# A change to a kernel

A Trainium2 kernel in Tile. Each change is traced through the code before it is run; then its result is given, and at the end why.

## The inputs

From the reference program:

~~~python
D_MODEL = 1024
BATCH = 1
SEQ = 1024
DEPTH = 1
CHUNK = 64
EPS = 1e-6
GDN_HEADS = 4
GDN_DK = 128
GDN_DV = 128
GDN_CONV = 4
ATT_HEADS = 8
ATT_DH = 64
ATT_BAND = 9
REL_CLIP = 128
D_FF = 2816
FFN_CONV = 3
KEY_A = GDN_HEADS * GDN_DK
VAL_A = GDN_HEADS * GDN_DV
WIDTH_B = ATT_HEADS * ATT_DH
IN_SIZES = (KEY_A, KEY_A, VAL_A, VAL_A, GDN_HEADS, GDN_HEADS,
            WIDTH_B, WIDTH_B, WIDTH_B, D_MODEL, D_MODEL)
IN_SPLITS = tuple(sum(IN_SIZES[:i + 1]) for i in range(len(IN_SIZES) - 1))
D_IN = sum(IN_SIZES)
CONV_A = 2 * KEY_A + VAL_A
kernel_name = "hybrid_gdn_bandattn_convffn"
_drawn_inputs = setup_inputs
def setup_inputs(seed: int = 0) -> dict:
    key = jax.random.key(seed)
    ks = jax.random.split(key, 20)
    f32 = jnp.float32
    nrm = lambda k, shape, s: jax.random.normal(k, shape, f32) * s
    gain = lambda k, shape: 1.0 + 0.02 * jax.random.normal(k, shape, f32)
    dt = jnp.exp(jax.random.uniform(ks[4], (DEPTH, GDN_HEADS), f32, np.log(1e-3), np.log(1e-1)))
    return {
        "x": nrm(ks[0], (BATCH, SEQ, D_MODEL), 1.0),
        "norm_mix_w": gain(ks[1], (DEPTH, D_MODEL)),
        "w_in": nrm(ks[2], (DEPTH, D_MODEL, D_IN), D_MODEL ** -0.5),
        "conv_qkv_w": nrm(ks[3], (DEPTH, GDN_CONV, CONV_A), GDN_CONV ** -0.5),
        "a_log": jnp.log(jax.random.uniform(ks[5], (DEPTH, GDN_HEADS), f32, 1.0, 16.0)),
        "dt_bias": dt + jnp.log(-jnp.expm1(-dt)),
        "gdn_norm_w": gain(ks[6], (DEPTH, GDN_DV)),
        "w_branch_a": nrm(ks[7], (DEPTH, VAL_A, D_MODEL), VAL_A ** -0.5),
        "w_branch_b": nrm(ks[8], (DEPTH, WIDTH_B, D_MODEL), WIDTH_B ** -0.5),
        "rel_bias": nrm(ks[9], (DEPTH, ATT_HEADS, 2 * REL_CLIP + 1), 0.5),
        "w_out": nrm(ks[10], (DEPTH, D_MODEL, D_MODEL), D_MODEL ** -0.5),
        "norm_ffn_w": gain(ks[11], (DEPTH, D_MODEL)),
        "w_up": nrm(ks[12], (DEPTH, D_MODEL, 2 * D_FF), D_MODEL ** -0.5),
        "conv_ffn_w": nrm(ks[13], (DEPTH, FFN_CONV, 2 * D_FF), FFN_CONV ** -0.5),
        "conv_ffn_b": nrm(ks[14], (DEPTH, 2 * D_FF), 0.02),
        "w_down": nrm(ks[15], (DEPTH, D_FF, D_MODEL), D_FF ** -0.5),
        "norm_final_w": gain(ks[16], (D_MODEL,)),
    }
def setup_inputs(seed=0):
    import zlib
    import numpy as np
    out = dict(_drawn_inputs(seed))
    spreads = {}
    factors = {'norm_mix_w': 4.481,
     'gdn_norm_w': 7.719,
     'norm_ffn_w': 13.458,
     'conv_ffn_b': 13.927,
     'norm_final_w': 8.202,
     'rel_bias': 3.069}
    for name, (base, spread) in spreads.items():
        noise = np.random.default_rng([zlib.crc32(name.encode()), seed]).standard_normal(out[name].shape)
        drawn = base * np.exp(spread * noise) if base else spread * noise
        out[name] = __import__('jax').numpy.asarray(drawn.astype(out[name].dtype))
    for name, factor in factors.items():
        out[name] = (out[name] * factor).astype(out[name].dtype)
    return out
~~~

## The kernel

This version passes the check below. Parts that the changes do not touch are left out, as marked.

~~~python
import itertools
import concourse.bass as bass
import concourse.tile as tile
from concourse import bass_utils, mybir
from concourse._compat import with_exitstack
from contextlib import ExitStack
F32 = mybir.dt.float32
F32R = mybir.dt.float32r
BF16 = mybir.dt.bfloat16
AF = mybir.ActivationFunctionType
ALU = mybir.AluOpType
AX = mybir.AxisListType
PSUM = bass.MemoryType.PSUM
DRAM = bass.MemoryType.DRAM
P = 128
D = 1024
KT = D // P
T = 1024
NT = T // P
HN = 512
# ... lines 21 to 25 left out
EPS = 1e-6
# ... lines 27 to 41 left out
def hybrid_kernel(ctx: ExitStack, tc: tile.TileContext, a):
    nc = tc.nc
    last = {}
    def mm(*args, **kw):
        last["mm"] = nc.tensor.matmul(*args, **kw).ins
    def behind(key="mm"):
        return tc.issue_after(last[key])
    cst = ctx.enter_context(tc.tile_pool(name="cst", bufs=1))
    wst = ctx.enter_context(tc.tile_pool(name="wst", bufs=2))
    sml = ctx.enter_context(tc.tile_pool(name="sml", bufs=8))
    stg = ctx.enter_context(tc.tile_pool(name="stg", bufs=2))
    bigx = ExitStack()
    big = bigx.enter_context(tc.tile_pool(name="big", bufs=1))
    dp = ctx.enter_context(tc.tile_pool(name="dp", bufs=1, space=DRAM))
    BH = big.tile([P, KT, T], F32R, name="BH")
    BL = big.tile([P, KT, T], F32R, name="BL")
    ident = cst.tile([P, P], F32, name="ident")
    mhalf = cst.tile([P, 24], F32, name="mhalf")
    nc.vector.memset(mhalf, -0.5)
    def rsqrt(out, in_):
        n = in_.shape[-1]
        nc.gpsimd.tensor_tensor(out=out, in0=in_, in1=mhalf[:, 0:n], op=ALU.pow)
    def split(src, hi, lo, eng=None):
        nc.scalar.copy(hi, src)
# ... lines 66 to 79 left out
    def proj_into(ps, w, xh, xl, nk, e):
        wh, wl = w
        s = slice(e * HN, (e + 1) * HN)
        for k in range(nk):
            mm(ps[:, s], wh[:, k, :], xh[:, k, s], start=k == 0, stop=False)
            mm(ps[:, s], wh[:, k, :], xl[:, k, s], start=False, stop=False)
            mm(ps[:, s], wl[:, k, :], xh[:, k, s], start=False, stop=k == nk - 1)
    def proj(pool, w, xh, xl, nk):
        wh, wl = w
        ps = pool.tile([P, T], F32, tag="mm", name="psproj")
        for k in range(nk):
            for w_, x_, st, sp in ((wh, xh, k == 0, False), (wh, xl, False, False), (wl, xh, False, k == nk - 1)):
                for e in range(2):
                    s = slice(e * HN, (e + 1) * HN)
                    mm(ps[:, s], w_[:, k, :], x_[:, k, s], start=st, stop=sp)
# ... lines 95 to 99 left out
    def proj_half(w, xh, xl, nk, e, ps=None):
        wh, wl = w
        if ps is None:
            ps = psP.tile([P, HN], F32, tag="p", name="psph")
        s = slice(e * HN, (e + 1) * HN)
        for k in range(nk):
            mm(ps, wh[:, k, :], xs(xh, k, s), start=k == 0, stop=False)
            mm(ps, wh[:, k, :], xs(xl, k, s), start=False, stop=False)
            mm(ps, wl[:, k, :], xs(xh, k, s), start=False, stop=k == nk - 1)
            if side:
                with behind():
                    side.pop(0)()
            if k in at:
                at.pop(k)()
        return ps, s
    def norm_tile(t, xt, wb, pool, psum, tag):
        junk = pool.tile([P, D], F32, tag="nh", name="junk")
        ssq = sml.tile([P, 1], F32, tag="ssq", name="ssq")
        nc.scalar.activation(junk, xt, AF.Square, accum_out=ssq)
        ms = sml.tile([P, 1], F32, tag="ms", name="ms")
        nc.vector.tensor_scalar(out=ms, in0=ssq, scalar1=1.0 / D, scalar2=EPS, op0=ALU.mult, op1=ALU.add)
        rs = sml.tile([P, 1], F32, tag="rs", name="rs")
        rsqrt(rs, ms)
        ht = pool.tile([P, D], F32, tag="nh", name="ht")
        nc.vector.scalar_tensor_tensor(out=ht, in0=xt, scalar=rs, in1=wb, op0=ALU.mult, op1=ALU.mult)
        s = slice(t * P, (t + 1) * P)
        for e in range(2):
            ps = psum.tile([P, HN], F32, tag=tag, name="pst")
            for i in range(4):
                k = 4 * e + i
                nc.tensor.transpose(out=ps[:, i * P:(i + 1) * P], in_=ht[:, k * P:(k + 1) * P], identity=ident)
            pv = ps.rearrange("p (k t) -> p k t", t=P)
            ks = slice(4 * e, 4 * e + 4)
            nc.scalar.copy(BH[:, ks, s], pv)
            nc.vector.tensor_tensor(out=BL[:, ks, s], in0=pv, in1=BH.bitcast(F32)[:, ks, s], op=ALU.subtract)
    psx = ExitStack()
    psP = psx.enter_context(tc.tile_pool(name="psP", bufs=2, space=PSUM))
    psy = ExitStack()
    psa = psy.enter_context(tc.tile_pool(name="psa", bufs=3, space=PSUM))
    psc = psy.enter_context(tc.tile_pool(name="psc", bufs=3, space=PSUM))
    dO = dp.tile([GH, P, T], F32, name="dO")
    dG = dp.tile([2 * KT, P, T], F32, name="dG")
    def gate(i):
        w = load_w(a["w_tiles"][4 * GH + 12 + i])
        gt = stg.tile([P, T], F32, tag="gt", name="gt")
        for e in range(2):
            ps, s = proj_half(w, BH, BL, KT, e)
            nc.vector.tensor_mul(gt[:, s], ps, rb[:, s])
# ... lines 148 to 152 left out
    gates = itertools.chain.from_iterable(gate(i) for i in range(2 * KT))
    def weave(main, fill, n_main, n_fill):
        done = 0
        for i, _ in enumerate(main):
            while done * n_main < (i + 1) * n_fill:
                next(fill, None)
                done += 1
        for _ in fill:
# ... lines 161 to 163 left out
    gp = gx.enter_context(tc.tile_pool(name="gp", bufs=1, reuse_waits="tile"))
    gc = gx.enter_context(tc.tile_pool(name="gc", bufs=1, reuse_waits="tile"))
    gd = gx.enter_context(tc.tile_pool(name="gd", bufs=2, space=DRAM))
    warm = gp.tile([P, HN], BF16, tag="O", name="warm")
    nc.vector.memset(warm, 0.0)
    psw = psc.tile([P, HN], F32, tag="c", name="pswarm")
    for _ in range(WARM):
        mm(psw, warm[:, 0:P], warm, start=True, stop=True)
    ones2 = gc.tile([P, P], F32, name="ones2")
    nc.vector.memset(ones2, 1.0)
    prm = gc.tile([P, 129], F32, name="prm")
    nc.sync.dma_start(prm, a["prm"])
    nw = prm[:, 49:57]
    rb = cst.tile([P, T], F32, name="rb")
    ws = []
    def first_x(e, step, weights={}):
        s = slice(e * HN, (e + 1) * HN)
        for q in range(2):
            xT = gp.tile([P, 4, HN], F32, tag="WQ", name="xT", bufs=3)
            for j in range(4):
                k = 4 * q + j
                if j % step == 0:
                    nc.sync.dma_start(xT[:, j:j + step, :],
                                      a["xT"][k * P:(k + step) * P, s].rearrange("(k p) t -> p k t", p=P))
                for w_, k0, k1 in weights.get(k, ()):
                    first_w(w_, slice(k0, k1))
                nc.scalar.activation(BH[:, k, s], xT[:, j, :], AF.Copy, scale=nw[:, k:k + 1])
# ... lines 191 to 212 stand in the diff
    def first_w(w_, k):
        wraw, whi, wlo, src = ws[w_]
        nc.sync.dma_start(wraw[:, k], a["w_tiles"][src][:, k])
        split(wraw[:, k], whi[:, k], wlo[:, k], nc.vector)
    first_x(0, 1, {0: ((0, 0, 2), (1, 0, 2), (2, 0, 2)), 2: ((0, 2, 4), (1, 2, 4), (2, 2, 4)),
# ... lines 218 to 224 stand in the diff
    nc.vector.tensor_copy(wba2[:, :, 0:8], wba)
    nc.vector.tensor_tensor(out=wba2[:, :, 8:16], in0=wba, in1=wba2.bitcast(F32)[:, :, 0:8], op=ALU.subtract)
    cw = prm[:, 0:48].rearrange("p (t j) -> p t j", j=4)
    nc.vector.tensor_scalar_mul(prm[:, 0:49], prm[:, 0:49], 0.5)
    gnw = prm[:, 48:49]
    dtb = prm[:, 57:61]
    nea = prm[:, 61:65]
# ... lines 232 to 238 stand in the diff
    chA, chB = cm[:, 384:512], cm[:, 512:640]
    cn = gc.tile([P, 384], F32, name="cn")
# ... lines 241 to 254 stand in the diff
        psg = psa.tile([P, HN], F32, tag="a", name="psbat")
        for p in range(NT):
            mm(psg[:, p * 8:(p + 1) * 8], baf[0:32, p * P:(p + 1) * P], fold, start=True, stop=True)
        bav = psg[:, 0:64].rearrange("p (n c) -> p n c", c=8)
        beta = gc.tile([P, NT, GH], F32, name="beta")
        nc.scalar.activation(beta, bav[:, :, 0:GH], AF.Exp, scale=-1.0)
        nc.vector.tensor_scalar_add(beta, beta, 1.0)
        nc.vector.reciprocal(beta, beta)
        tt = gc.tile([P, NT, GH], F32, name="tt")
        nc.vector.tensor_tensor(out=tt, in0=bav[:, :, GH:8], in1=dtb.unsqueeze(1).broadcast_to([P, NT, GH]), op=ALU.add)
        mx = gc.tile([P, NT, GH], F32, name="mx")
        nc.vector.tensor_scalar_max(mx, tt, 0.0)
        na = gc.tile([P, NT, GH], F32, name="na")
        nc.vector.scalar_tensor_tensor(out=na, in0=mx, scalar=-2.0, in1=tt, op0=ALU.mult, op1=ALU.add)
        y = gc.tile([P, NT, GH], F32, name="y")
        nc.scalar.activation(y, na, AF.Exp)
        u1 = gc.tile([P, NT, GH], F32, name="u1")
        nc.vector.tensor_scalar_add(u1, y, 1.0)
        lnu = gc.tile([P, NT, GH], F32, name="lnu")
        nc.scalar.activation(lnu, u1, AF.Ln)
        dl = gc.tile([P, NT, GH], F32, name="dl")
        nc.vector.scalar_tensor_tensor(out=dl, in0=u1, scalar=-1.0, in1=y, op0=ALU.add, op1=ALU.subtract)
        ru = gc.tile([P, NT, GH], F32, name="ru")
# ... lines 278 to 282 left out
        nc.vector.tensor_tensor(out=g, in0=lnu, in1=nea.unsqueeze(1).broadcast_to([P, NT, GH]), op=ALU.mult)
# ... lines 284 to 287 left out
        nc.scalar.copy(mleR, mle)
        mgtR = gc.tile([P, P], F32R, name="mgtR")
        nc.scalar.copy(mgtR, mgt)
        psd = psa.tile([P, HN], F32, tag="a", name="psdec")
# ... lines 292 to 305 left out
    for i in range(2):
        t_ = gp.tile([P, NT, P], F32, name=f"ptA{i}")
        ptA.append(t_)
    for i in range(1):
        t_ = gp.tile([P, NT, P], F32, name=f"zt{i}")
        zts.append(t_)
    Kds = []
    for i in range(2):
        t_ = gp.tile([P, NT, 2, P], F32, name=f"Kd{i}")
        Kds.append(t_)
    def bc3(ap, n):
        return ap.unsqueeze(2).broadcast_to([P, NT, n])
    def conv_silu(ti, out, w=None, ps0=None):
        w = w or load_w(a["w_tiles"][ti])
        tail = sml.tile([P, 4], F32, tag="tail", name="tail")
        for e in range(2):
            ps, s = ps0(e) if ps0 else proj_half(w, BH, BL, KT, e)
# ... lines 323 to 327 left out
            nc.vector.tensor_mul(u[:, 4:], ps, rb[:, s])
# ... lines 329 to 332 left out
            for j in (1, 2, 3):
                nc.vector.scalar_tensor_tensor(out=acc, in0=u[:, 4 - j:4 - j + HN], scalar=cw[:, ti, 3 - j:4 - j],
                                               in1=acc, op0=ALU.mult, op1=ALU.add)
# ... lines 336 to 341 left out
            nc.vector.scalar_tensor_tensor(out=o, in0=th, scalar=1.0, in1=acc, op0=ALU.add, op1=ALU.mult)
            yield
    def gdn_qkv(h, w=(None, None, None), ps0=(None, None, None)):
        WQ = gp.tile([P, NT, 256], F32, tag="WQ", name="WQ", bufs=3)
        kf = gw.tile([P, T], F32, tag="kf", name="kf")
        vf = gw.tile([P, T], F32, tag="vf", name="vf")
# ... lines 348 to 351 left out
    def gdn_prep(c):
# ... lines 353 to 356 left out
        for m_, n_ in zip(m64, ("gs", "gi")):
# ... lines 358 to 360 left out
            en.tensor_tensor(out=gh, in0=m_, in1=bc3(ghi.bitcast(F32)[:, :, h], CH), op=ALU.mult)
            en.tensor_tensor(out=gl, in0=m_, in1=bc3(glo.bitcast(F32)[:, :, h], CH), op=ALU.mult)
            gms.append((gh.rearrange("p n j -> p (n j)"), gl.rearrange("p n j -> p (n j)")))
# ... lines 364 to 373 left out
        for e in range(2):
            psk = psa.tile([P, HN], F32, tag="a", name="psk")
            for i in range(4):
                p = 4 * e + i
                nc.tensor.transpose(out=psk[:, i * P:(i + 1) * P], in_=kf[:, p * P:(p + 1) * P], identity=ident)
            pks.append(psk.rearrange("p (n d) -> p n d", d=P))
            nc.scalar.copy(nKs[:, 4 * e:4 * e + 4, :], pks[e])
            for i in range(4):
                nc.scalar.activation(jk, nKs[:, 4 * e + i, :], AF.Square, accum_out=ssk[:, 4 * e + i:4 * e + i + 1])
        nc.gpsimd.tensor_scalar_add(ssk, ssk, EPS)
        rsqrt(rk, ssk)
# ... lines 385 to 388 left out
    def gdn_prep2(c):
        h, WQ, kf, vf, nKs, Vs, nks, bv, nb, gms, m64 = (c[n] for n in ("h", "WQ", "kf", "vf", "nKs", "Vs", "nks", "bv", "nb", "gms", "m64"))
        for e in range(2):
            psv = psa.tile([P, HN], F32, tag="a", name="psv")
            for i in range(4):
                p = 4 * e + i
                nc.tensor.transpose(out=psv[:, i * P:(i + 1) * P], in_=vf[:, p * P:(p + 1) * P], identity=ident)
            nc.scalar.copy(Vs[:, 4 * e:4 * e + 4, :], psv.rearrange("p (n d) -> p n d", d=P))
        psd = psa.tile([P, HN], F32, tag="a", name="psd")
        mm(psd, mleR, gms[0][0], start=True, stop=False)
        mm(psd, mleR, gms[0][1], start=False, stop=True)
# ... lines 400 to 402 left out
        nc.gpsimd.tensor_tensor(out=mb, in0=ngt64.unsqueeze(1).broadcast_to([P, NT, CH]), in1=bc3(nb, CH), op=ALU.mult)
        psd2 = psa.tile([P, HN], F32, tag="a", name="psd2")
        mm(psd2, mgtR, gms[1][0], start=True, stop=False)
        mm(psd2, mgtR, gms[1][1], start=False, stop=True)
        decT = gp.tile([P, NT, CH], F32, tag="decT", name="decT")
        last["exp"] = nc.scalar.activation(decT.rearrange("p n j -> p (n j)"), psd2, AF.Exp).ins
        nc.vector.tensor_tensor(out=decT, in0=decT, in1=m64[1], op=ALU.mult)
        psG = psa.tile([P, HN], F32, tag="a", name="psG")
# ... lines 411 to 415 left out
        nc.vector.tensor_tensor(out=nL, in0=psG.rearrange("p (n j) -> p n j", j=CH), in1=decb, op=ALU.mult)
        nc.gpsimd.tensor_tensor(out=nL, in0=nL, in1=mb, op=ALU.mult)
# ... lines 418 to 424 left out
        psQ = psa.tile([P, HN], F32, tag="a", name="psQ")
# ... lines 426 to 430 left out
        with behind("exp"):
            for p in range(NT):
                for e in range(2):
                    r = slice(e * CH, (e + 1) * CH)
# ... lines 435 to 438 left out
        for e in range(2):
            r = slice(e * CH, (e + 1) * CH)
            nc.vector.tensor_tensor(out=pt[r, :, (1 - e) * CH:(2 - e) * CH],
                                    in0=psQ[r].rearrange("p (n j) -> p n j", j=CH), in1=decT[r], op=ALU.mult)
        c["pt"] = pt
    def gdn_solve_start(c):
        Zt = gp.tile([P, 8, 32], F32, tag="Zt", name="Zt")
        tmp = gp.tile([P, 8, 32], F32, tag="tmp", name="tmp")
        nc.vector.tensor_copy(tmp, E8)
        nc.vector.tensor_copy(Zt[:, :, 0:1], E8[:, :, 0:1])
        c.update(Zt=Zt, tmp=tmp)
        solve_step(c, 1)
    def solve_step(c, i):
        Zt, tmp, Lr = c["Zt"], c["tmp"], c["Lr"]
        nc.vector.tensor_tensor(out=tmp[:, :, 0:i], in0=Zt[:, :, 0:i],
                                in1=Lr[:, i:i + 1, 0:i].broadcast_to([P, 8, i]), op=ALU.mult)
        nc.vector.tensor_reduce(out=Zt[:, :, i:i + 1], in_=tmp[:, :, 0:i + 1], axis=AX.X, op=ALU.add)
    def gdn_solve(c):
        for i in range(2, 32):
            solve_step(c, i)
        Zt = c["Zt"]
        dZ = gd.tile([4, NT, 32, 32], F32, tag="dZ", name="dZ")
        nc.sync.dma_start(bass.AP(tensor=dZ.tensor, offset=dZ.offset, ap=[[256, P], [1, 256]]),
                          Zt.rearrange("p a c -> p (a c)"))
        zt = zts[0]
        for b in (1, 3, 0, 2):
            r = slice(b * 32, (b + 1) * 32)
            nc.sync.dma_start(zt[r, :, r], dZ[b].rearrange("n a c -> a n c"))
    def gdn_apply(c):
        nL, zt = c["nL"], zts[0]
        Z11 = gp.tile([P, NT, 32], F32, tag="Z11", name="Z11")
        psx1 = psa.tile([P, HN], F32, tag="a", name="psB1")
        B1 = gp.tile([P, NT, 32], F32, tag="B1", name="B1")
        psx2 = psa.tile([P, HN], F32, tag="a", name="psZ21")
        rr = [(slice(e * CH, e * CH + 32), slice(e * CH + 32, (e + 1) * CH)) for e in range(2)]
        for r0, r1 in rr:
            nc.vector.transpose(out=Z11[r0], in_=zt[r0, :, r0])
# ... lines 476 to 478 left out
        for r0, r1 in rr:
            nc.scalar.copy(B1[r0].rearrange("p n j -> p (n j)"), psx1[r0, 0:256])
        for p in range(NT):
            for r0, r1 in rr:
                mm(psx2[r0, p * 32:(p + 1) * 32], Z11[r0, p, :], B1[r0, p, :], start=True, stop=True)
        for r0, r1 in rr:
            nc.scalar.copy(zt[r0, :, r1], psx2[r0, 0:256].rearrange("p (n j) -> p n j", j=32))
        WQ, nKs, Vs = c["WQ"], c["nKs"], c["Vs"]
        U = gp.tile([P, NT, P], F32, tag="U", name="U")
        for q in range(2):
            n = slice(4 * q, 4 * q + 4)
            psW = psa.tile([P, HN], F32, tag="a", name="psW")
# ... lines 491 to 493 left out
            for e in range(2):
                nc.scalar.copy(WQ[:, n, e * 192:e * 192 + CH], w4[:, :, e, :])
            psU = psa.tile([P, HN], F32, tag="a", name="psU")
            for i in range(4):
                mm(psU[:, i * P:(i + 1) * P], zt[:, 4 * q + i, :], Vs[:, 4 * q + i, :], start=True, stop=True)
            nc.scalar.copy(U[:, n, :], psU.rearrange("p (n d) -> p n d", d=P))
        c["U"] = U
    def gdn_chain(c):
        h, WQ, U, Kd, pt = c["h"], c["WQ"], c["U"], c["Kd"], c["pt"]
        O = gp.tile([P, NT, P], F32, tag="O", name="O")
        c["O"] = O
        S = gp.tile([P, P], F32, tag="S", name="S", bufs=3)
        nc.vector.memset(S, 0.0)
        for p in range(NT):
            for e in range(2):
                r = slice(e * CH, (e + 1) * CH)
                rx = slice((1 - e) * CH, (2 - e) * CH)
                ps = psc.tile([P, P], F32, tag="c", name="psws")
# ... lines 512 to 514 left out
                ps2 = psc.tile([P, P], F32, tag="c", name="pss")
                mm(ps2, Kd[:, p, e, :], U[:, p, :], start=True, stop=True)
                S2 = gp.tile([P, P], F32, tag="S", name="S", bufs=3)
                last["dve"] = nc.vector.scalar_tensor_tensor(out=S2, in0=S, scalar=eg[:, 3 + e, p, h:h + 1], in1=ps2,
                                                             op0=ALU.mult, op1=ALU.add).ins
                S = S2
            ps3 = psc.tile([P, P], F32, tag="c", name="pso")
# ... lines 522 to 524 left out
    def gdn_z(c):
        h = c["h"]
        w = load_w(a["w_tiles"][3 * GH + h])
        zs = gp.tile([P, T], F32, tag="zs", name="zs")
        for e in range(2):
            ps, s = proj_half(w, BH, BL, KT, e)
            th = gw.tile([P, HN], F32, tag="th", name="zth", bufs=2)
            nc.vector.tensor_mul(zs[:, s], ps, rb[:, s])
            nc.scalar.activation(th, zs[:, s], AF.Tanh, scale=0.5)
            if e:
                c["zf"]()
            def zf(th=th, s=s):
                with behind():
                    nc.vector.scalar_tensor_tensor(out=zs[:, s], in0=th, scalar=1.0, in1=zs[:, s], op0=ALU.add,
                                                   op1=ALU.mult)
            c["zf"] = zf
            yield
        c["zs"] = zs
    def gdn_qnorm(c):
        sqq = gp.tile([P, NT, P], F32, tag="zs", name="sqq")
        nc.scalar.activation(sqq, c["WQ"][:, :, 64:192], AF.Square)
        psn = psc.tile([P, 256], F32, tag="c", name="psn")
        def sums():
            for j in range(4):
                mm(psn[j * 32:(j + 1) * 32], ones2[:, 0:32], sqq[:, 2 * j:2 * j + 2, :].rearrange("p n t -> p (n t)"),
                   start=True, stop=True)
        side.append(sums)
        c["psn"] = psn
    def gdn_qnorm2(c):
        sn = gp.tile([P, 256], F32, tag="B1", name="sn")
        nc.scalar.copy(sn, c["psn"])
# ... lines 556 to 562 left out
    def gdn_rms(c):
        O, sx = c["O"], c["sx"]
        sq = gp.tile([P, NT], F32, tag="sqo", name="sqo", bufs=2)
        jk = gp.tile([P, P], F32, tag="jk", name="jk")
        for p in range(NT):
            nc.scalar.activation(jk, O[:, p, :], AF.Square, accum_out=sq[:, p:p + 1])
        nc.vector.tensor_scalar(out=sx, in0=sx, scalar1=EPS, scalar2=EPS * 128.0 * 128.0, op0=ALU.add, op1=ALU.mult)
        m = gp.tile([P, NT], F32, tag="mo", name="mo", bufs=2)
        nc.vector.tensor_add(m, sq, sx)
        nc.vector.tensor_scalar_mul(m, m, 1.0 / 128.0)
        r = gp.tile([P, NT], F32, tag="ro", name="ro", bufs=2)
        rsqrt(r, m)
        for p in range(NT):
            nc.scalar.activation(O[:, p, :], O[:, p, :], AF.Copy, scale=r[:, p:p + 1])
    def gdn_out(c):
        h, O, zs = c["h"], c["O"], c["zs"]
        oaT = stg.tile([P, T], F32, tag="gt", name="oaT")
        for q in range(2):
            ps = psc.tile([P, HN], F32, tag="c", name="psoT")
            for i in range(4):
                nc.tensor.transpose(out=ps[:, i * P:(i + 1) * P], in_=O[:, 4 * q + i, :], identity=ident)
            s = slice(q * HN, (q + 1) * HN)
            pv = ps.rearrange("p (n e t) -> p n e t", e=2, t=CH)
            zv = zs[:, s].rearrange("p (n e t) -> p n e t", e=2, t=CH)
            ov = oaT[:, s].rearrange("p (n e t) -> p n e t", e=2, t=CH)
            for e in range(2):
# ... lines 589 to 618 stand in the diff
        more = h + 2 < GH
        with tc.high_priority(offset=PRI):
            steps_c = gdn_chain(cs[h]) if h >= 0 else iter(())
            if h + 1 < GH:
                for _ in range(C1[i_s]):
                    next(steps_c, None)
                gdn_prep(cs[h + 1])
                for _ in range(C2[i_s]):
                    next(steps_c, None)
                if h >= 0:
                    with behind():
                        gdn_prep2(cs[h + 1])
                for _ in range(C3[i_s]):
                    next(steps_c, None)
                if h >= 0:
                    with behind("dve"):
                        gdn_solve_start(cs[h + 1])
            for _ in steps_c:
                pass
            if h >= 0 and h + 1 < GH:
                gdn_solve(cs[h + 1])
        if h >= 0:
            for _ in cs[h].get("z") or gdn_z(cs[h]):
                pass
# ... lines 643 to 645 left out
        if more:
            c, steps = gdn_qkv(h + 2)
            cs.append(c)
            cs[h + 1]["z"] = gdn_z(cs[h + 1])
            fill = steps + fill + [itertools.islice(cs[h + 1]["z"], 1)]
        fill = itertools.chain(*fill)
        n = 0
        while True:
            if h + 1 < GH and n == QN[i_s]:
                gdn_qnorm(cs[h + 1])
            if h + 1 < GH and n == APP[i_s]:
                def apply(c=cs[h + 1]):
                    with tc.high_priority(offset=PRI), behind():
# ... lines 659 to 663 left out
            got = next(fill, "end") != "end"
# ... lines 665 to 673 left out
            if n == PR0 and h < 0:
                with tc.high_priority(offset=PRI), behind():
# ... lines 676 to 678 left out
            if h >= 0 and n == OUT[i_s]:
                with tc.high_priority(offset=PRI), behind():
                    gdn_out(cs[h])
            n += 1
            if not got and n > 8:
# ... lines 684 to 692 left out
    obT = obp2.tile([P, 4, T], F32, name="obT")
# ... lines 694 to 699 left out
    for i in range(2):
# ... lines 701 to 705 left out
        PT.append((ph, pl))
    W0 = 4 * GH
    Kls = {}
    def lows(i):
        if i not in Kls:
            Kls[i] = [(aq0, aq1)[i].tile([P, T], F32R, name=f"Kl{j}") for j in range(2)]
# ... lines 712 to 714 left out
    def att_qkv(pr, c):
        c["pr"] = pr
        aq = (aq0, aq1)[pr % 2]
        Q = [aq.tile([P, T], F32R, tag=f"Q{j}", name=f"Q{j}") for j in range(2)]
        Kh = [aq.tile([P, T], F32R, tag=f"Kh{j}", name=f"Kh{j}") for j in range(2)]
# ... lines 720 to 723 left out
        def scaled(w, e):
            ps, s = proj_half(w, BH, BL, KT, e)
            u = ap_.tile([P, HN], F32, tag="u", name="u", bufs=2)
            nc.vector.tensor_mul(u, ps, rb[:, s])
            return u, s
        def q_half(w, e):
            ps, s = scaled(w, e)
            for j in range(2):
                r = slice(j * 64, (j + 1) * 64)
                x = slice((1 - j) * 64, (2 - j) * 64)
                nc.scalar.activation(Q[j][r, s], ps[r], AF.Copy, scale=0.125)
                nc.vector.scalar_tensor_tensor(out=Q[j][x, s], in0=ps[r], scalar=0.125, in1=Q[j].bitcast(F32)[r, s],
                                               op0=ALU.mult, op1=ALU.subtract)
        def k_half(w, e):
            ps, s = scaled(w, e)
            for j in range(2):
                r = slice(j * 64, (j + 1) * 64)
                x = slice((1 - j) * 64, (2 - j) * 64)
                nc.scalar.copy(Kh[j][r, s], ps[r])
                nc.scalar.copy(Kh[j][x, s], ps[r])
                nc.vector.tensor_tensor(out=Kl[j][r, s], in0=ps[r], in1=Kh[j].bitcast(F32)[r, s], op=ALU.subtract)
        def v_half(e):
            ps = psP.tile([P, HN], F32, tag="p", name="psvt")
            for t in range(4):
                nc.tensor.transpose(out=ps[:, t * P:(t + 1) * P], in_=vT[e][:, t * P:(t + 1) * P],
                                    identity=ident)
            pv = ps.rearrange("p (n j d) -> p n j d", j=2, d=64)
            n = slice(4 * e, 4 * e + 4)
            for j in range(2):
                nc.scalar.copy(V[:, n, j * 192:j * 192 + 64], pv[:, :, j, :])
# ... lines 754 to 772 left out
    def att_head(c, j):
# ... lines 774 to 776 left out
        own = slice(j * 64, (j + 1) * 64)
# ... lines 778 to 781 left out
        def scores(t):
# ... lines 783 to 786 left out
            pss = psS.tile([P, T], F32, tag="s", name="pss")
            pieces = ((0, 384), (384, 640)) if nk == 5 else ((0, max(n, 256)),)
            q = Q[:, t * P:(t + 1) * P]
            for s0, s1 in pieces:
                ks = slice(k0 * P + s0, k0 * P + s1)
                mm(pss[:, o + s0:o + s1], q, Kh[:, ks], start=True, stop=False)
            for s0, s1 in pieces:
                ks = slice(k0 * P + s0, k0 * P + s1)
                mm(pss[:, o + s0:o + s1], q, Kl[:, ks], start=False, stop=True)
            Sb = ap_.tile([P, BAND], F32, tag="Sb", name="Sb", bufs=3)
            st_ = sml.tile([P, 4], F32, tag="ast", name="ast")
            nc.vector.tensor_tensor_reduce(out=Sb[:, 0:n], in0=pss[:, o:o + n], in1=bias[:, BAND - n:BAND],
                                           scale=1.0, scalar=0.0, op0=ALU.add, op1=ALU.max,
# ... lines 800 to 805 left out
        def weighted(t, Sb, nk, k0):
            gq, e = t // 2, t % 2
            ph, pl = PT[gq % 2]
            es = slice(e * P, (e + 1) * P)
            for i0 in range(0, nk, 3):
                m = min(3, nk - i0)
                psp = psT.tile([P, 384], F32, tag="t", name="psp")
                for i in range(m):
                    nc.tensor.transpose(out=psp[:, i * P:(i + 1) * P], in_=Sb[:, (i0 + i) * P:(i0 + i + 1) * P],
                                        identity=ident)
                s0 = k0 + i0 - (2 * gq - 4)
                pv = psp[:, 0:m * P].rearrange("p (n q) -> p n q", q=P)
                nc.scalar.copy(ph[:, s0:s0 + m, es], pv)
                nc.vector.tensor_tensor(out=pl[:, s0:s0 + m, es], in0=pv, in1=ph.bitcast(F32)[:, s0:s0 + m, es],
                                        op=ALU.subtract)
        def values(gq):
# ... lines 822 to 828 left out
            oth = slice((1 - j) * 64, (2 - j) * 64)
            out = obT[own, pr, gq * 256:(gq + 1) * 256]
            nc.scalar.copy(out, pso[oth])
# ... lines 832 to 834 left out
    def att_pair(c):
        todo = []
        pv = []
        def turn():
            w, x, v = todo.pop(0)
            w(x)
            if v:
                pv.append(v)
            elif pv:
                pv.pop(0)()
        for j in range(2):
            for sc, wt, v in att_head(c, j):
                todo.append((wt, sc(), v))
# ... lines 848 to 856 left out
    def load_oa(k, pool):
        oh.append(pool.tile([P, T], F32R, name=f"oh{k}"))
        ol.append(pool.tile([P, T], F32R, name=f"ol{k}"))
        oaT = stg.tile([P, T], F32, tag="gt", name="oaT")
# ... lines 861 to 863 left out
    for _ in att_qkv(0, c):
# ... lines 865 to 878 left out
    def load_wout(k, pool):
        raw = wst.tile([P, KT, P], F32, tag="raw", name="woraw")
        nc.sync.dma_start(raw.rearrange("p k c -> p (k c)"), a["w_out"][k * P:(k + 1) * P, :])
        hi = pool.tile([P, D], F32R, name=f"woh{k}")
        lo = pool.tile([P, D], F32R, name=f"wol{k}")
# ... lines 884 to 889 left out
    bh = [mw.tile([P, T], F32R, name=f"bh{k}") for k in range(4)]
    bl = [mw.tile([P, T], F32R, name=f"bl{k}") for k in range(4)]
# ... lines 892 to 894 left out
    for o in range(KT):
        wa = load_w(a["w_ba_t"][o])
        wb_ = load_w(a["w_bb_t"][o])
        for e in range(2):
# ... lines 899 to 901 left out
            nc.sync.dma_start(tb, dG[KT + o][:, e * HN:(e + 1) * HN])
            ps, s = proj_half(wa, oh, ol, 4, e)
            nc.vector.scalar_tensor_tensor(out=ta, in0=ta, scalar=1.0, in1=ps, op0=ALU.add, op1=ALU.mult)
            ps, s = proj_half(wb_, bh, bl, 4, e)
            nc.vector.scalar_tensor_tensor(out=tb, in0=tb, scalar=1.0, in1=ps, op0=ALU.add, op1=ALU.mult)
            nc.vector.tensor_add(ta, ta, tb)
            split(ta, BH[:, o, s], BL[:, o, s], nc.vector)
        if o % 2 == 1:
            wout.append(load_wout(o // 2, wo1))
# ... lines 911 to 913 left out
    stp = ctx.enter_context(tc.tile_pool(name="stp", bufs=1, side="right", reuse_waits="tile"))
# ... lines 915 to 918 left out
    for k in range(4, KT):
        wout.append(load_wout(k, wo2))
# ... lines 921 to 923 left out
    h0, h1 = slice(0, HN), slice(HN, T)
    k0, k1 = slice(0, 4), slice(4, 8)
    dX = dp.tile([NT, P, D], F32, name="dX")
    nc.sync.dma_start(rb, a["norm_ffn_w"].partition_broadcast(P))
    def ps_tile(name):
        return psF.tile([P, HN], F32, tag="mm", name=name)
    def out_tile(t, fill=None):
        xt = stg.tile([P, D], F32, tag="gt", name="xt2")
        nc.sync.dma_start(xt, a["x"][t * P:(t + 1) * P, :])
        s = slice(t * P, (t + 1) * P)
        for es in (h0, h1):
            ps = ps_tile("psout")
            for k in range(KT):
                for l_, i, st_, sp in ((BH, 0, k == 0, False), (BH, 1, False, False), (BL, 0, False, k == KT - 1)):
                    mm(ps, l_[:, k, s], wout[k][i][:, es], start=st_, stop=sp)
                if fill and es is h1 and k == 3:
                    with behind():
                        next(fill)
            nc.vector.scalar_tensor_tensor(out=xt[:, es], in0=ps, scalar=0.5, in1=xt[:, es], op0=ALU.mult, op1=ALU.add)
# ... lines 943 to 945 left out
    def norm_operands_(t, xt, pool, tag):
        ht = pool.tile([P, D], F32, tag=tag, name="ht", bufs=4 if tag == "y" else 2)
        ssq = sml.tile([P, 1], F32, tag="ssq", name="ssq")
        nc.scalar.activation(ht, xt, AF.Square, accum_out=ssq)
        ms = sml.tile([P, 1], F32, tag="ms", name="ms")
        nc.vector.tensor_scalar(out=ms, in0=ssq, scalar1=1.0 / D, scalar2=EPS, op0=ALU.mult, op1=ALU.add)
        rs = sml.tile([P, 1], F32, tag="rs", name="rs")
        rsqrt(rs, ms)
        nc.vector.scalar_tensor_tensor(out=ht, in0=xt, scalar=rs, in1=rb, op0=ALU.mult, op1=ALU.mult)
        yield
        pv = []
        for ks in (k0, k1):
            ps = ps_tile("pst")
            for i in range(4):
                nc.tensor.transpose(out=ps[:, i * P:(i + 1) * P], in_=ht[:, (ks.start + i) * P:(ks.start + i + 1) * P],
                                    identity=ident)
            pv.append(ps.rearrange("p (k t) -> p k t", t=P))
        yield pv
        s = slice(t * P, (t + 1) * P)
        if t < 4:
            hf = wst.tile([P, KT, P], F32, tag="lo", name="hf")
            for ks, p in zip((k0, k1), pv):
                nc.scalar.copy(BH[:, ks, s], p)
                nc.vector.tensor_tensor(out=BL[:, ks, s], in0=p, in1=BH.bitcast(F32)[:, ks, s], op=ALU.subtract)
# ... lines 970 to 988 left out
    def norm_operands(t, xt, pool, tag, by_steps=False):
        steps = norm_operands_(t, xt, pool, tag)
        if by_steps:
            return steps
        for _ in steps:
# ... lines 994 to 1055 left out
        (wh, wl), (xh, xl) = w, Xb[x]
# ... lines 1057 to 1069 left out
    V, S, G, Q = Pinned(nc.vector), Pinned(nc.scalar), Pinned(nc.gpsimd), Pinned(nc.sync)
# ... lines 1071 to 1158 left out
    for i, t in enumerate(order):
        if t == order[-1]:
# ... lines 1161 to 1165 left out
            steps = up_operands(o, S, G)
# ... lines 1167 to 1188 left out
    for _ in up_gates(o1, S, V, fw):
# ... lines 1190 to 1210 left out
    for _ in range(2):
# ... lines 1212 to 1222 left out
    for _ in steps:
        pass
    steps = steps1
# ... lines 1226 to 1252 left out
    for _ in steps:
        pass
    for _ in up_gates(nxt, S, G):
        pass
    steps = up_operands(nxt, S, G)
# ... lines 1258 to 1276 left out
    for _ in steps:
        pass
    ys.append(p.yu)
    after = up_load(3, Q)
# ... lines 1281 to 1337 left out
    def down_mm(ps, s, t, start, stop, es=slice(0, HN), **kw):
        ah, al, j = opa[s]
        wh, wl = opw[s]
# ... lines 1341 to 1350 left out
    def down_step(s):
        pi, f = divmod(s, FH)
        q, ai, ac, first, dest = plan[pi]
# ... lines 1354 to 1363 left out
    for n in range(2, FT):
# ... lines 1365 to 1371 left out
        steps = up_operands(nxt, S, G) if more else iter(())
# ... lines 1373 to 1452 left out
    for t_ in ("p1", "q"):
        whs.append(stp.tile([P, HN], F32R, tag=t_, name="wdh", bufs=2))
        wls.append(stp.tile([P, HN], F32R, tag=t_, name="wdl", bufs=2))
# ... lines 1456 to 1460 left out
    for _ in a_sums(ys[0], p.yu, FH - 1):
# ... lines 1462 to 1485 left out
    def final(t, ssqs):
        ms = sml.tile([P, 1], F32, tag="ms", name="msf")
        V.tensor_scalar(out=ms, in0=ssqs[0], scalar1=1.0 / D, scalar2=EPS, op0=ALU.mult, op1=ALU.add)
        for i, q_ in enumerate(ssqs[1:]):
            m2 = fd.tile([P, 1], F32, tag=f"ms{i}", name="msf", bufs=4)
            V.scalar_tensor_tensor(out=m2, in0=q_, scalar=1.0 / D, in1=ms, op0=ALU.mult, op1=ALU.add)
            ms = m2
        rs = sml.tile([P, 1], F32, tag="rs", name="rsf")
# ... lines 1494 to 1506 left out
    def norm_steps():
        ssq, rs = {}, {}
        for i in range(6):
            if i < 4:
                ssq[i] = sml.tile([P, 1], F32, tag="ssq", name="ssqf")
# ... lines 1512 to 1522 left out
    for k in range(2, (NS + 1) // 2):
# ... lines 1524 to 1526 left out
        while loads and loads[0][0] <= s + 1:
            _, d_, s_ = loads.pop(0)
# ... lines 1529 to 1533 left out
        for _ in range(min(3, len(evac))):
# ... lines 1535 to 1539 left out
        for _ in range(2):
# ... lines 1541 to 1543 left out
    for _ in normed:
# ... lines 1545 to 1553 left out
    ssqs = [[s0] for s0 in s0s]
# ... lines 1555 to 1626 left out
~~~

## The check

Each version is built for the chip and then run in the instruction-level simulator with its race detector on. The run must end, and the outputs must be finite and agree with the reference within bounds. A version can fail by a data race, a semaphore race, a deadlock, NaN or inf, wrong values, a read of memory that it has not written, or a refusal by the build. The simulator fills memory that was never written with NaN and refuses most reads of bytes that still belong to an earlier tile. Tile gives a tile its slot at its first write; tiles of one tag take their slots in the order in which the code first writes them, while other ready work may be reordered; a deadlock over slots is found when the kernel is built.

## Change 1, to the kernel above

~~~diff
--- before.py
+++ after.py
@@ -191,22 +191,28 @@
                 nc.vector.scalar_tensor_tensor(out=BL[:, k, s], in0=xT[:, j, :], scalar=nw[:, k:k + 1],
                                                in1=BH.bitcast(F32)[:, k, s], op0=ALU.mult, op1=ALU.subtract)
     def first_rms(e):
-        s = slice(e * HN, (e + 1) * HN)
-        psr = psa.tile([P, HN], F32, tag="a", name="psrb")
+        ssqs = []
         for i in range(4):
             pool, tag = ((gp, "U"), (gp, "Lr"), (stg, "gt"), (stg, "gt"))[i]
             xt = pool.tile([P, D], F32, tag=tag, name="xt")
             nc.sync.dma_start(xt, a["x"][(4 * e + i) * P:(4 * e + i + 1) * P, :])
             ssq = sml.tile([P, 1], F32, tag="ssq", name="ssq")
             nc.scalar.activation(xt, xt, AF.Square, accum_out=ssq)
-            ms = sml.tile([P, 1], F32, tag="ms", name="ms")
-            nc.vector.tensor_scalar(out=ms, in0=ssq, scalar1=1.0 / D, scalar2=EPS, op0=ALU.mult, op1=ALU.add)
-            rs = sml.tile([P, 1], F32, tag="rs", name="rs")
-            rsqrt(rs, ms)
-            dg = gp.tile([P, P], F32, tag=("Zt", "tmp", "Z11", "B1")[i], name="dg")
-            nc.vector.tensor_scalar_mul(dg, ident, rs)
-            mm(psr[:, i * P:(i + 1) * P], ones2, dg, start=True, stop=True)
-        nc.scalar.copy(rb[:, s], psr)
+            ssqs.append(ssq)
+        def rms():
+            s = slice(e * HN, (e + 1) * HN)
+            psr = psa.tile([P, HN], F32, tag="a", name="psrb")
+            for i in range(4):
+                ms = sml.tile([P, 1], F32, tag="ms", name="ms")
+                nc.vector.tensor_scalar(out=ms, in0=ssqs[i], scalar1=1.0 / D, scalar2=EPS, op0=ALU.mult, op1=ALU.add)
+                rs = sml.tile([P, 1], F32, tag="rs", name="rs")
+                rsqrt(rs, ms)
+                dg = gp.tile([P, P], F32, tag=("Zt", "tmp", "Z11", "B1")[i], name="dg")
+                nc.vector.tensor_scalar_mul(dg, ident, rs)
+                with behind():
+                    mm(psr[:, i * P:(i + 1) * P], ones2, dg, start=True, stop=True)
+            nc.scalar.copy(rb[:, s], psr)
+        return rms
     for pool, tags, src in ((wst, ("raw", "hi", "lo"), GH), (wst, ("raw", "hi", "lo"), 0),
                             (gw, ("kf", "nKs", "Vs"), 2 * GH)):
         ws.append([pool.tile([P, KT, P], dt, tag=tg, name="wf") for dt, tg in zip((F32, F32R, F32R), tags)] + [src])
@@ -218,7 +224,7 @@
                    4: ((0, 4, 8), (1, 4, 8), (2, 4, 8))})
     ws = [w_[1:3] for w_ in ws]
     nc.sync.dma_start(ident, a["consts"][:, 0:P])
-    first_rms(0)
+    rms = [first_rms(0)]
     wba = prm[:, 65:129].rearrange("p (k c) -> p k c", c=8)
     wba2 = gp.tile([P, KT, 32], F32R, tag="mb", name="wba2")
     nc.vector.memset(wba2.bitcast(F32), 0.0)
@@ -232,7 +238,24 @@
     nc.scalar.activation(nea, nea, AF.Exp)
     nc.vector.tensor_scalar_mul(nea, nea, -1.0)
     first_x(1, 2)
-    first_rms(1)
+    baf = gp.tile([P, T], F32, tag="zs", name="baf")
+    def ba_half(e):
+        s = slice(e * HN, (e + 1) * HN)
+        psb = psc.tile([P, HN], F32, tag="c", name="psba")
+        for k in range(KT):
+            mm(psb[0:32], wba2[:, k, :], BH[:, k, s], start=k == 0, stop=False)
+            mm(psb[0:32], wba2[:, k, :], BL[:, k, s], start=False, stop=k == KT - 1)
+        rms[e]()
+        nc.vector.tensor_mul(baf[0:32, s], psb[0:32], rb[0:32, s])
+    first = [psP.tile([P, HN], F32, tag="p", name="psph") for _ in range(2)]
+    first.append(psc.tile([P, HN], F32, tag="c", name="psph"))
+    for k in range(KT):
+        for (wh, wl), ps in zip(ws, first):
+            mm(ps, wh[:, k, :], BH[:, k, 0:HN], start=k == 0, stop=False)
+            mm(ps, wh[:, k, :], BL[:, k, 0:HN], start=False, stop=False)
+            mm(ps, wl[:, k, :], BH[:, k, 0:HN], start=False, stop=k == KT - 1)
+    ba_half(0)
+    rms.append(first_rms(1))
     cm = gp.tile([P, 640], F32, tag="O", name="cm")
     nc.sync.dma_start(cm, a["consts"][:, P:P + 640])
     mle, mle_sw, mgt = cm[:, 0:128], cm[:, 128:256], cm[:, 256:384]
@@ -241,14 +264,6 @@
     nc.sync.dma_start(cn, a["consts"][:, P + 640:P + 1024])
     mle64, mgt64 = cn[:, 0:64], cn[:, 64:128]
     E8 = cn[:, 128:384].rearrange("p (a c) -> p a c", c=32)
-    baf = gp.tile([P, T], F32, tag="zs", name="baf")
-    def ba_half(e):
-        s = slice(e * HN, (e + 1) * HN)
-        psb = psc.tile([P, HN], F32, tag="c", name="psba")
-        for k in range(KT):
-            mm(psb[0:32], wba2[:, k, :], BH[:, k, s], start=k == 0, stop=False)
-            mm(psb[0:32], wba2[:, k, :], BL[:, k, s], start=False, stop=k == KT - 1)
-        nc.vector.tensor_mul(baf[0:32, s], psb[0:32], rb[0:32, s])
     fold = gc.tile([32, 8], F32, name="fold")
     nc.sync.dma_start(fold, a["fold"])
     def decays():
@@ -589,30 +604,21 @@
                 nc.vector.scalar_tensor_tensor(out=ov[:, :, e, :], in0=pv[:, :, 1 - e, :], scalar=gnw[:, 0:1],
                                                in1=zv[:, :, e, :], op0=ALU.mult, op1=ALU.mult)
         nc.sync.dma_start(dO[h], oaT)
-    first = [psP.tile([P, HN], F32, tag="p", name="psph") for _ in range(2)]
-    first.append(psc.tile([P, HN], F32, tag="c", name="psph"))
-    for k in range(KT):
-        for (wh, wl), ps in zip(ws, first):
-            mm(ps, wh[:, k, :], BH[:, k, 0:HN], start=k == 0, stop=False)
-            mm(ps, wh[:, k, :], BL[:, k, 0:HN], start=False, stop=False)
-            mm(ps, wl[:, k, :], BH[:, k, 0:HN], start=False, stop=k == KT - 1)
     def first_half(i):
         def ps(e):
             if e == 0:
                 return first[i], slice(0, HN)
             pool, tag = ((psa, "a"), (psa, "a"), (psc, "c"))[i]
-            return proj_half(ws[i], BH, BL, KT, e, pool.tile([P, HN], F32, tag=tag, name="psph"))
+            got = proj_half(ws[i], BH, BL, KT, e, pool.tile([P, HN], F32, tag=tag, name="psph"))
+            if i == 0:
+                ba_half(e)
+            return got
         return ps
     c, steps = gdn_qkv(0, ws, [first_half(i) for i in range(3)])
     cs = [c]
     for e in range(2):
-        if e == 0:
-            ba_half(e)
-        next(steps[0])
-        if e == 1:
-            ba_half(e)
-        next(steps[1])
-        next(steps[2])
+        for st in steps:
+            next(st)
     beta, g, ghi, glo, mleR, mgtR, eg, neg0, ngt64 = decays()
     for h in range(-1, GH):
         i_s = h + 1
~~~

### Trace

**Step 1. The diff in order.**
- `first_rms(e)`: keeps four loads `xt` (tags `U`, `Lr`, `gt`, `gt`) and four `ssq` (`sml`, 8 slots). It returns a closure `rms` holding the `psr` tile (`psa` tag `a`), `ms`, `rs`, `dg` (tags `Zt`, `tmp`, `Z11`, `B1`), the `ones2` matmuls, now under `behind()`, and the copy to `rb[:, s]`.
- `rms = [first_rms(0)]`: closure list in the kernel body.
- After `first_x(1, 2)`: `baf` and `ba_half` move up. `ba_half` now calls `rms[e]()` before its multiply. The `first` tiles and their 72 matmuls move up; then `ba_half(0)` and `rms.append(first_rms(1))`.
- The old `baf`/`ba_half` and `first` blocks are removed from their later places.
- `first_half`: for `i == 0`, `e == 1`, calls `ba_half(1)` after `proj_half`.
- The driver loop becomes `for st in steps: next(st)`, with no `ba_half` calls.

**Step 2. Names and closures.**
Inside `first_rms`, `def rms()` is local to that function, while `rms[e]()` in `ba_half` looks up the outer list. Does the inner def shadow the list there? No, since they are different scopes. `ssqs` and `e` belong to each `first_rms` call, so closure 0 has e=0 and closure 1 has e=1, whatever the outer loops do to `e`. At `ba_half(0)` the list has length 1 and index 0 exists. Index 1 is appended on the next line, before any `next(st)`. `mm`, `behind`, `ones2`, `ident`, `mhalf`, `psP` and `psc` are all bound earlier.

**Step 3. Data for the moved `first` matmuls.**
They read `BH[:, k, 0:HN]` and `BL[:, k, 0:HN]`. `first_x(0, 1, ...)` wrote both for k = 0..7. The weights are `whi`, `wlo` from `first_w`, called with k ranges 0-2, 2-4 and 4-8 for all three weights, so all eight k slices exist. `ws = [w_[1:3] for w_ in ws]` runs before the move target, so unpacking `(wh, wl)` is valid. At k=0 the start flag is on the first of 3 matmuls per tile; at k=4 none starts; at k=7 the third stops. The three groups interleave, and a `first_mm` clears a bank × quadrant as the Trainium skill (PSUM page) states. The three tiles are separate live PSUM tiles, each a whole 2 KiB bank, so no group clears another.

**Step 4. `ba_half(0)`.**
It reads `wba2`, whose memset, copy and subtract into columns 0:8 and 8:16 stand before `first_x(1, 2)`. Columns 16:32 are zeros from the memset. `psb[0:32]` gets 16 matmuls, one start and one stop. Then `rms[0]()` runs: `ms` from `ssqs[i]`, `rs` by the Pool pow, `dg = ident * rs`, and a matmul to columns i*128. The `ident` load precedes `first_rms(0)`, and `ones2` is memset near the top. Then `rb[:, 0:512]` is written by `nc.scalar.copy(rb[:, s], psr)`, and only afterwards in program order does `tensor_mul(baf[0:32, s], psb[0:32], rb[0:32, s])` read it. The dependence is tracked, and that multiply has one PSUM and one SBUF input, legal for VectorE.
Does the start=True of each `psr` matmul disturb neighbours? It clears bits, not data, and each is a complete one-matmul group in its own columns, so the four results stay.

**Step 5. `behind()` edges.**
`behind()` evaluates `last["mm"]` before the body's `mm` replaces it. In e=0, i=0 the predecessor is the k=7 BL matmul of `psb`; for i=1..3 it is the preceding `ones2` matmul. Every edge points from a new instruction to an older one on TensorE. Could it close a cycle? The older matmul would have to depend on the new one. The `psb` matmuls depend on `wba2`, BH and BL only, none of which needs `rb`. No cycle arises.

**Step 6. Second half.**
`first_rms(1)` loads rows 512..1023. Its `xt` tiles reuse `U`, `Lr` and the two `gt` slots. The previous holders' last access is the in-place Square, which does not wait on the deferred part. `ssq` count: 4 + 4 = 8, exactly the slots of `sml`. The first four are read in `rms[0]()` anyway, before the later four are made, so even a shared slot would be consumed. No other printed `ssq` tile is made before `rms[1]()`.
The `dg` tiles of e=1 are first written when `ba_half(1)` runs, at trip e=1 of the driver. Each waits for the e=0 `dg` matmul, already ordered earlier. Other printed users of `Zt`, `tmp`, `Z11`, `B1` (`gdn_solve_start`, `gdn_apply`, `gdn_qnorm2`) come after `decays()`, which follows the loop.

**Step 7. Is `rb[:, 512:]` written before it is read?**
Trip e=0 of the driver: `first_half(i)(0)` returns `first[i]` and `slice(0, HN)`, and the convolutions read `rb[:, 0:512]`, written. Trip e=1, `steps[0]`: `ps0(1)` runs `proj_half`, then `ba_half(1)`, which runs `rms[1]()` and fills `rb[:, 512:1024]`. Only after the return does `nc.vector.tensor_mul(u[:, 4:], ps, rb[:, s])` execute. `steps[1]` and `steps[2]` follow. This needs `steps[0]` to carry `ps0[0]`; the lines building the list (348 to 351) are left out. The weight order (source `GH`, 0, `2 * GH`) and the old driver's indices 0, 1, 2 agree with a three-entry list in order, and nothing printed contradicts it.

**Step 8. PSUM slots.**
`psP` 2, `psa` 3, `psc` 3: eight banks. Two `first` tiles fill `psP`; no other `psP` tile is requested before they are evacuated, since `first_half` passes its own tile at e=1. `psc`: `pswarm`, `first[2]`, `psb` e=0 are three; `pswarm` is free after its matmuls. At e=1, `psb` reuses `pswarm`'s slot. The next, `psph` of i=2, needs a free slot, and `first[2]` is read by the e=0 trip already. `psa`: `psr` e=0, `psph` of i=0, `psr` e=1 fill three; `psph` of i=1 takes the first, freed by the `rb` copy. While `ba_half(1)` waits, `psph` of i=0 is held for `rb`; `psr` needs a different slot, which is free. No circular wait.

**Step 9. SBUF tags moved earlier.**
`baf` has tag `zs`, first written before `cm`. `cm` has tag `O`, a different tag. `gdn_z` and `sqq` write `zs` after `decays()` has read `baf`. `kf` is written in the e=0 trip over the raw third weight, whose readers (the splits) are long past; `nKs` and `Vs` hold its hi and lo halves until i=2, e=1, and `gdn_prep` comes after. The third weight's matmuls at e=1 therefore still see them. Tile sizes are unchanged, so no space sum is needed.

**Step 10. `decays` and values.**
`decays()` reads `baf[0:32, p*128:...]` for p = 0..7: columns 0..511 from `ba_half(0)`, 512..1023 from `ba_half(1)`, both emitted. Is `ba_half(0)` run twice? `first_half(0)(0)` returns early before the new call, so no. The arithmetic of the mean, EPS and pow is the same as before, merely later.

**Step 11. Forecast.**
No fault is met. The riskiest new access is the read of `rb[:, 512:]` in the e=1 convolution. It is closed by `ba_half(e)` standing before `return got` for `i == 0`, given the list order that the hidden lines set. The change reorders emission while each producer still precedes its consumers. The forecast is a pass, with the unseen construction of `steps` as the remaining doubt.

Verdict before the run: it passes the check (chance of passing: 88 in 100).

### Result

The version passed the check.

## Why change 1 passed

A near version read memory that it had not written, or went out of bounds:

~~~text
RuntimeError: Attempt to read data for sbuf tensor rb_114 (id: 13) accessed memory that's uninitialized
~~~

From that version to this one:

~~~diff
--- before.py
+++ after.py
@@ -192,5 +192,5 @@
                                                in1=BH.bitcast(F32)[:, k, s], op0=ALU.mult, op1=ALU.subtract)
     def first_rms(e):
-        dgs = []
+        ssqs = []
         for i in range(4):
             pool, tag = ((gp, "U"), (gp, "Lr"), (stg, "gt"), (stg, "gt"))[i]
@@ -199,17 +199,17 @@
             ssq = sml.tile([P, 1], F32, tag="ssq", name="ssq")
             nc.scalar.activation(xt, xt, AF.Square, accum_out=ssq)
-            ms = sml.tile([P, 1], F32, tag="ms", name="ms")
-            nc.vector.tensor_scalar(out=ms, in0=ssq, scalar1=1.0 / D, scalar2=EPS, op0=ALU.mult, op1=ALU.add)
-            rs = sml.tile([P, 1], F32, tag="rs", name="rs")
-            rsqrt(rs, ms)
-            dg = gp.tile([P, P], F32, tag=("Zt", "tmp", "Z11", "B1")[i], name="dg")
-            nc.vector.tensor_scalar_mul(dg, ident, rs)
-            dgs.append(dg)
+            ssqs.append(ssq)
         def rms():
             s = slice(e * HN, (e + 1) * HN)
             psr = psa.tile([P, HN], F32, tag="a", name="psrb")
-            with behind():
-                for i in range(4):
-                    mm(psr[:, i * P:(i + 1) * P], ones2, dgs[i], start=True, stop=True)
+            for i in range(4):
+                ms = sml.tile([P, 1], F32, tag="ms", name="ms")
+                nc.vector.tensor_scalar(out=ms, in0=ssqs[i], scalar1=1.0 / D, scalar2=EPS, op0=ALU.mult, op1=ALU.add)
+                rs = sml.tile([P, 1], F32, tag="rs", name="rs")
+                rsqrt(rs, ms)
+                dg = gp.tile([P, P], F32, tag=("Zt", "tmp", "Z11", "B1")[i], name="dg")
+                nc.vector.tensor_scalar_mul(dg, ident, rs)
+                with behind():
+                    mm(psr[:, i * P:(i + 1) * P], ones2, dg, start=True, stop=True)
             nc.scalar.copy(rb[:, s], psr)
         return rms
@@ -610,14 +610,14 @@
                 return first[i], slice(0, HN)
             pool, tag = ((psa, "a"), (psa, "a"), (psc, "c"))[i]
-            return proj_half(ws[i], BH, BL, KT, e, pool.tile([P, HN], F32, tag=tag, name="psph"))
+            got = proj_half(ws[i], BH, BL, KT, e, pool.tile([P, HN], F32, tag=tag, name="psph"))
+            if i == 0:
+                ba_half(e)
+            return got
         return ps
     c, steps = gdn_qkv(0, ws, [first_half(i) for i in range(3)])
     cs = [c]
     for e in range(2):
-        next(steps[0])
-        if e == 1:
-            ba_half(e)
-        next(steps[1])
-        next(steps[2])
+        for st in steps:
+            next(st)
     beta, g, ghi, glo, mleR, mgtR, eg, neg0, ngt64 = decays()
     for h in range(-1, GH):
~~~

The deferred `rms[1]()` is now the only printed writer of `rb[:, 512:1024]` before the convolutions (the load of `norm_ffn_w` into `rb` comes much later), and `conv_silu` reads that half in `nc.vector.tensor_mul(u[:, 4:], ps, rb[:, s])` at its second trip. The lines that keep this right are `if i == 0:` and `ba_half(e)`, placed before `return got`. `ba_half(1)` calls `rms[e]()`, whose `nc.scalar.copy(rb[:, s], psr)` is issued before control returns to the multiply. For the first half, `ba_half(0)` runs before the driver loop.

The near version had `next(steps[0])` first and `if e == 1: ba_half(e)` after it. The first projection's second-half multiply was therefore written ahead of the copy that fills `rb`. The message names `rb_114` as uninitialized but names no instruction; that multiply is likely the reader. The rule comes from the code and the message: a dependence follows the order in which the code writes the accesses, so a read written before its producer cannot wait for it.

In the kernel before the change, `first_rms(1)` filled `rb` immediately, so a `ba_half(1)` after `next(steps[0])` was harmless. The move of `ms`, `rs` and `dg` into the closure does not touch this order.

On a chip. No chip run of this version is shown, and a pass in the simulator leaves that open.

The trace in hindsight. The forecast was right. Step 7 decided it: it set the call inside `first_half` against the multiply by `rb[:, s]` and found the write first. The recounts hold: 72 matmuls for `first`, 8 `ssq` tiles on 8 slots, and psum pools of 2, 3 and 3 banks. Step 7 rested on left-out lines for how `steps` is built; the clean run settles that `rb` is filled in time there. It also settles that the slots of steps 8 and 9 bring no deadlock when the kernel is built. Step 9 did not cover `wba2`, which holds tag `mb` until `ba_half(1)`; the printed writer of `mb`, in `gdn_prep2`, comes after that call.

To carry over. When a change defers a tile's write into a closure, find every reader in the order the generators really run, and check that the closure is called before the first read of each half, including reads inside a helper that calls back for its operand.
